# A change to a kernel

A Trainium2 kernel in raw Bass. Each change is traced through the code before it is run; then its result is given, and at the end why.

## The inputs

From the reference program:

~~~python
D_MODEL = 1024
BATCH = 1
SEQ = 512
DEPTH = 1
HG_HEADS = 4
HG_KDIM = 128
HG_VDIM = 128
HG_WIDTH = HG_HEADS * HG_KDIM
HG_CHUNK = 64
ATT_GROUPS = ((128, 1), (512, 4), (2048, 16))
ATT_HEADS_PER_GROUP = 4
ATT_HEAD_DIM = 128
N_ATT_HEADS = ATT_HEADS_PER_GROUP * len(ATT_GROUPS)
ATT_QKV_WIDTH = N_ATT_HEADS * ATT_HEAD_DIM
ATT_WIDTH = ATT_HEADS_PER_GROUP * ATT_HEAD_DIM
ATT_BLOCK = 128
ALIBI_MAX = 8.0
COL_WIDTHS = (HG_WIDTH, HG_WIDTH, HG_HEADS * HG_VDIM, HG_HEADS * HG_VDIM,
              ATT_QKV_WIDTH, ATT_QKV_WIDTH, ATT_QKV_WIDTH, D_MODEL, D_MODEL)
IN_COLS = sum(COL_WIDTHS)
D_FF = 2816
CONV_W = 3
N_MOD = 6
EPS = 1e-6
kernel_name = "hybrid_hgrn2_dilated_attn_convffn_adaln"
_drawn_inputs = setup_inputs
def setup_inputs(seed: int = 0) -> dict:
    key = jax.random.key(seed)
    ks = jax.random.split(key, 18)
    nrm = jax.random.normal
    f32 = jnp.float32
    D = D_MODEL
    return {
        "x": nrm(ks[0], (BATCH, SEQ, D), f32),
        "c": nrm(ks[1], (BATCH, D), f32),
        "w_ada": nrm(ks[2], (DEPTH, D, N_MOD * D), f32) * (0.5 * D ** -0.5),
        "b_ada": nrm(ks[3], (DEPTH, N_MOD * D), f32) * 0.01,
        "g_norm_mix": 1.0 + 0.02 * nrm(ks[4], (DEPTH, D), f32),
        "w_in": nrm(ks[5], (DEPTH, D, IN_COLS), f32) * D ** -0.5,
        "lb_logits": 0.1 * nrm(ks[6], (DEPTH + 1, HG_WIDTH), f32),
        "g_hg_norm": 1.0 + 0.02 * nrm(ks[7], (DEPTH, HG_HEADS, HG_VDIM), f32),
        "w_branch_a": nrm(ks[8], (DEPTH, HG_HEADS * HG_VDIM, D), f32) * (HG_HEADS * HG_VDIM) ** -0.5,
        "w_branch_b": nrm(ks[9], (DEPTH, ATT_WIDTH, D), f32) * ATT_WIDTH ** -0.5,
        "w_out": nrm(ks[10], (DEPTH, D, D), f32) * D ** -0.5,
        "g_norm_ffn": 1.0 + 0.02 * nrm(ks[11], (DEPTH, D), f32),
        "w_up": nrm(ks[12], (DEPTH, D, 2 * D_FF), f32) * D ** -0.5,
        "conv_w": nrm(ks[13], (DEPTH, CONV_W, D_FF), f32) * CONV_W ** -0.5,
        "conv_b": 0.01 * nrm(ks[14], (DEPTH, D_FF), f32),
        "w_down": nrm(ks[15], (DEPTH, D_FF, D), f32) * D_FF ** -0.5,
        "g_final": 1.0 + 0.02 * nrm(ks[16], (D,), f32),
    }
def setup_inputs(seed=0):
    import zlib
    import numpy as np
    out = dict(_drawn_inputs(seed))
    spreads = {}
    factors = {'b_ada': 3.143,
     'g_norm_mix': 4.412,
     'lb_logits': 8.0,
     'g_hg_norm': 7.074,
     'g_norm_ffn': 13.767,
     'conv_b': 39.059,
     'g_final': 8.287}
    for name, (base, spread) in spreads.items():
        noise = np.random.default_rng([zlib.crc32(name.encode()), seed]).standard_normal(out[name].shape)
        drawn = base * np.exp(spread * noise) if base else spread * noise
        out[name] = __import__('jax').numpy.asarray(drawn.astype(out[name].dtype))
    for name, factor in factors.items():
        out[name] = (out[name] * factor).astype(out[name].dtype)
    return out
~~~

## The kernel

This version passes the check below. Parts that the changes do not touch are left out, as marked.

~~~python
from contextlib import ExitStack
import numpy as np
import concourse.bass as bass
from concourse import mybir
F32 = mybir.dt.float32
F32R = mybir.dt.float32r
I8 = mybir.dt.int8
ALU = mybir.AluOpType
ACT = mybir.ActivationFunctionType
AX_X = mybir.AxisListType.X
P = 128
D = 1024
S = 512
KT = D // P
TT = S // P
# ... lines 16 to 24 left out
FT = D_FF // P
# ... lines 26 to 37 left out
U_OUT = U_B + 2
# ... lines 39 to 45 left out
SLOT_DIAG = 4
SLOT_LEVEL = 6
SLOT_KDT, SLOT_UPD, SLOT_O, SLOT_SS = 12, 13, 15, 16
SLOT_STAT = U_PAIR + 3 * PAIRS + 2
# ... lines 50 to 87 stand in the diff
        if u >= 2:
            for t in range(tiles_of(u)):
                use(("g", u, t), "gemm")
        for name in small_products(u):
            use(name, "small")
    for k in range(KT):
        use(("xT", 1, k), "gates" if k < 3 else "small")
    base = list(uses)
    for i, name in enumerate(("gate0", "gate1", "val0", "val1")):
        table[name] = (i, base[i])
# ... lines 98 to 154 left out
def layer_kernel(nc, x, c, w_ada, b_ada, g_norm_mix, w_in, lb_logits, g_hg_norm, w_branch_a, w_branch_b, w_out,
                 g_norm_ffn, w_up, conv_w, conv_b, w_down, g_final, out):
    with ExitStack() as ctx:
        BASE = 16512
        def at(name, kb, shape, dt=F32):
            return nc.alloc_sbuf_tensor_at(name, shape, dt, offset=BASE + int(kb * KB))
        raw = [at(f"w_raw{i}", 120 + 8 * i, [P, 2048]) for i in range(2)]
        whi = [at(f"w_hi{i}", 136 + 8 * i, [P, 2048], F32R) for i in range(2)]
        wlo = [at(f"w_lo{i}", 152 + 8 * i, [P, 2048], F32R) for i in range(2)]
        raw.append(at("w_raw_2", 48, [P, 2048]))
        whi.append(at("w_hi_2", 64, [P, 2048], F32R))
        wlo.append(at("w_lo_2", 72, [P, 2048], F32R))
        h_hi = at("h_hi", 168, [P, KT, S], F32R)
# ... lines 168 to 175 stand in the diff
        hp = at("hp", 16, [P, HEADS, S])
        hv = at("hv", 24, [P, TT, HW])
        dec = at("dec", 32, [P, HEADS, S])
        zz = [at("z0", 40, [P, HEADS, S]), at("z1", 48, [P, HEADS, S])]
# ... lines 180 to 219 left out
        squares = at("squares", 184, [P, TT, D])
# ... lines 221 to 224 left out
        B_ADA, G_MIX, G_FFN, G_HG, LB, N_VEC = 0, 48, 56, 64, 68, 76
        off = 200.0
        def small(name, cols, rows=P, dt=F32):
# ... lines 228 to 232 left out
        ones = small("ones", P)
# ... lines 234 to 238 left out
        vec_rows = small("vec_rows", P, N_VEC)
        conv_rows = small("conv_rows", P, 88)
        vec = small("vec", N_VEC)
        convc = small("convc", 88)
        mod = small("mod", 48)
        csig = small("csig", 8)
        csilu = small("csilu", 8)
        lbd = small("lbd", 4)
        lb = small("lb", 4)
# ... lines 248 to 251 left out
        ssq = small("ssq", 12)
        ssp = small("ssp", 16)
        rstd = small("rstd", 12)
# ... lines 255 to 263 left out
        bank = [ctx.enter_context(nc.psum_tensor(f"bank{i}", [P, 512], F32)) for i in range(8)]
        def sem(name):
            return ctx.enter_context(nc.semaphore(name))
        full = [sem(f"bank_full{b}") for b in range(8)]
        free = [sem(f"bank_free{b}") for b in range(8)]
        raw_in = [sem(f"raw_in{i}") for i in range(2)]
        hi_done = sem("hi_done")
        share_in = [sem(f"share_in{j}") for j in range(KT // 2)]
        hi_share, lo_share = sem("hi_share"), sem("lo_share")
        lo_done = sem("lo_done")
        down_used = sem("down_used")
# ... lines 275 to 285 stand in the diff
        masks_done = sem("masks_done")
        consts = sem("consts")
        dchain = sem("dve_chain")
        glast_done = sem("glast_done")
        pchain = sem("pool_chain")
        csig_done, lbd_done = sem("csig_done"), sem("lbd_done")
        lb_done = sem("lb_done")
        sq_done = sem("sq_done")
        rstd_done = sem("rstd_done")
        xn_done = [sem("xn_act"), sem("xn_dve")]
        h_hi_done = sem("h_hi_done")
        h_lo_done = [sem("h_lo_even"), sem("h_lo_odd")]
        ssp_done = sem("ssp_done")
# ... lines 299 to 311 left out
        gp_done, x1_done = sem("gp_done"), sem("x1_done")
# ... lines 313 to 317 left out
        def claim(eng, name):
            b, n = BANKS[name]
            if n:
                eng.wait_ge(free[b], n)
            return bank[b]
        def filled(ins, name):
            ins.then_inc(full[BANKS[name][0]], 1)
        def ready(eng, name):
            b, n = BANKS[name]
            eng.wait_ge(full[b], n + 1)
            return bank[b]
        def release(ins, name):
            ins.then_inc(free[BANKS[name][0]], 1)
# ... lines 331 to 338 stand in the diff
            return w[0][:, bass.ds(c0, 256)].rearrange("(k p) c -> p k c", p=P)
        def unit_source(u):
            if u < U_PAIR:
                return cols_of(w_in, 256 * u)
            if u < U_HG:
                p, what = divmod(u - U_PAIR, 3)
                return cols_of(w_in, (C_AQ, C_AK, C_AV)[what] + 256 * p)
            if u < U_GA:
                return cols_of(w_in, C_HG + 256 * (u - U_HG))
            if u < U_A:
                return cols_of(w_in, C_GATES + 256 * (u - U_GA))
            if u < U_OUT:
                w, j = (w_branch_a, u - U_A) if u < U_B else (w_branch_b, u - U_B)
                return w[0][:, 512 * j:512 * j + 512].rearrange("(k p) c -> p k c", p=P)
            return cols_of(w_out, 256 * (u - U_OUT))
        x_tok = x[0].rearrange("(t p) d -> p t d", p=P)
# ... lines 355 to 357 left out
        def _(sp):
            def rows(dst, r0, src, n):
                sp.dma_start(dst[r0:r0 + n, :], src).then_inc(vec_in, 16)
            def load_unit(u, src, slot):
                sp.wait_ge(hi_done, u - 1)
                sp.wait_ge(lo_done, u - 1)
# ... lines 364 to 374 stand in the diff
                    rows(vec_rows, G_HG, g_hg_norm.rearrange("l h p -> (l h) p"), 4)
# ... lines 376 to 390 stand in the diff
                    sp.wait_ge(yblo_done, HEADS)
                    sp.dma_start(x1[:, :, :], x_tok).then_inc(x_again, 16)
                    sp.dma_start(gf_row[:, :], g_final.rearrange("(a d) -> a d", a=1).broadcast_to([P, D])).then_inc(gf_in, 16)
                if u >= 3:
                    load_unit(u, unit_source(u), u % 2)
                if u == MOD_SLOT:
# ... lines 397 to 403 stand in the diff
                load_unit(2 * i + U_UP + 1, cols_of(w_up, i * 256 + D_FF), 1)
            def down_rows(i):
                return w_down[0][bass.ds(i * 256, 256), :].rearrange("(k p) c -> p k c", p=P)
            with sp.Fori(0, FT // 4) as i:
# ... lines 408 to 410 left out
            pieces = [(t, slice(0, D)) for t in range(TT - 1)] + [(TT - 1, slice(512 * i, 512 * i + 512)) for i in range(2)]
            for i, (t, cols) in enumerate(pieces):
                if t < TT - 2:
                    sp.wait_ge(y_done, t + 1)
                else:
                    sp.wait_ge(y_last[i - (TT - 2)], 1)
                sp.dma_start(out_tok[:, t, cols], x1[:, t, cols]).then_inc(out_done, 16)
            sp.wait_ge(out_done, 16 * (TT + 1))
        @block.gpsimd
        def _(pool):
            n_chain = [0]
            def link(ins):
                n_chain[0] += 1
                ins.then_inc(pchain, 1)
                pool.wait_ge(pchain, n_chain[0])
# ... lines 426 to 433 left out
            def inverse_root(first, n):
                cols = slice(first, first + n)
                link(pool.tensor_scalar(rstd[:, cols], ssq[:, cols], 1.0 / D, EPS, ALU.mult, ALU.add))
                pool.tensor_tensor(rstd[:, cols], rstd[:, cols], mhalf[:, 0:n], ALU.pow).then_inc(rstd_done, 1)
# ... lines 438 to 447 left out
            def build_masks(levels):
                for j in levels:
                    half = 1 << j
# ... lines 451 to 454 left out
                    pool.affine_select(out=m, in_=m, compare_op=ALU.is_ge, fill=0.0, base=half - 1,
                                       pattern=[[0, 4], [2 * half, nb], [0, half]],
                                       channel_multiplier=-1).then_inc(masks_done, 1)
            def low_h(which, k):
                pool.wait_ge(h_hi_done, which * KT + k + 1)
                pool.tensor_tensor(h_lo[:, k, :], h_part(which, k), h_hi[:, k, :].bitcast(F32),
                                   ALU.subtract).then_inc(h_lo_done[1], 1)
            def low_part(u, slot):
                pool.wait_ge(hi_done, u + 1)
                for i in range(4):
                    cols = slice(512 * i, 512 * i + 512)
# ... lines 466 to 494 stand in the diff
                low_part(u, u % 2)
                build_masks(levels)
            with pool.Fori(0, U_UP // 2 - 3) as i:
                low_part(2 * i + 6, 0)
                low_part(2 * i + 7, 1)
            low_part(U_UP, 0)
            for t in range(TT):
                pool.wait_ge(ssq_done, t + 1)
                inverse_root(TT + t, 1)
# ... lines 504 to 511 left out
            for t in range(TT):
# ... lines 513 to 517 left out
                pool.wait_ge(sq_done, TT + 2 * t + 2)
                col = 2 * TT + t
                link(pool.tensor_tensor(ssq[:, col:col + 1], ssp[:, 2 * t:2 * t + 1], ssp[:, 2 * t + 1:2 * t + 2], ALU.add))
                inverse_root(col, 1)
        @block.scalar
        def _(act):
            def high_part(slot, landed, bufs=None):
                bufs = slot if bufs is None else bufs
                act.wait_ge(raw_in[slot], landed - 16)
                act.activation(whi[bufs][:, :], raw[bufs][:, :], ACT.Copy).then_inc(hi_done, 1)
            def unit_high(u):
# ... lines 529 to 535 stand in the diff
            b = ready(act, "cT")
            act.activation(csig[:, :], b[:, 0:KT], ACT.Sigmoid).then_inc(csig_done, 1)
            def first_h(j):
                act.wait_ge(mod1_done, j + 1)
                for k in (2 * j, 2 * j + 1):
                    b = ready(act, ("xT", 0, k))
                    if k >= 4:
# ... lines 543 to 582 stand in the diff
                    act.activation(hp[:, :, :], hp[:, :, :], ACT.Ln).then_inc(logf_done, 1)
                if SLOT_LEVEL <= u < SLOT_LEVEL + LEVELS:
                    level_exp(u - SLOT_LEVEL)
                if u == SLOT_KDT:
# ... lines 587 to 599 left out
                if u == SLOT_SS + 1:
# ... lines 601 to 603 left out
                    for h in range(HEADS):
                        evacuated(act, ("ss", h))
                        act.activation(o_rs[:, h, :], o_rs[:, h, :], ACT.Exp, scale=-0.5).then_inc(rs_done, 1)
# ... lines 607 to 624 left out
                if SLOT_BC < u <= SLOT_BC + HEADS:
                    h = u - SLOT_BC - 1
                    act.wait_ge(ybfull_done, h + 1)
                    act.activation(yb_hi[:, h, :], og[:, 0, h, :], ACT.Copy).then_inc(ybhi_done, 1)
# ... lines 629 to 636 left out
            def level_exp(j):
                half = 1 << j
# ... lines 639 to 643 left out
            def softmax_exp(p):
                g, h0, _ = pair(p)
# ... lines 646 to 670 left out
            def evacuate(u):
# ... lines 672 to 692 left out
                elif U_HG <= u < U_GA:
                    for t in range(2):
# ... lines 695 to 698 left out
                        act.activation(sgt[:, h % 2, :], b[:, :], ACT.Sigmoid).then_inc(sig_done, 1)
                    for t in range(2):
                        h = 2 * (u - U_HG) + t
                        act.wait_ge(yfull_done, h + 1)
                        act.activation(ya_hi[:, h, :], yh[:, h, :], ACT.Copy).then_inc(yahi_done, 1)
# ... lines 704 to 710 left out
                elif U_B <= u < U_OUT:
                    if u == U_B:
                        act.wait_ge(yblo_done, HEADS)
                    for t in range(4):
                        f = 4 * (u - U_B) + t
                        act.wait_ge(mfull_done, f + 1)
                        act.activation(m_hi[:, f, :], sgb[:, f, :], ACT.Copy).then_inc(mhi_done, 1)
                elif u >= U_OUT:
                    v = u - U_OUT
                    for t in range(TT):
                        act.wait_ge(x1_done, TT * v + t + 1)
                        act.activation(xn_ffn[:, t, 256 * v:256 * v + 256], x1[:, t, 256 * v:256 * v + 256],
                                       ACT.Square, accum_out=ssp[:, 4 * t + v:4 * t + v + 1]).then_inc(ssp_done, 1)
# ... lines 724 to 726 left out
            def xn_again(t, cols):
                act.wait_ge(rstd_done, 2 + t)
                act.activation(xn_ffn[:, t, cols], x1[:, t, cols], ACT.Copy,
                               scale=rstd[:, TT + t:TT + t + 1]).then_inc(xn_done[0], 1)
# ... lines 731 to 737 left out
            for k in range(KT):
                evacuated(act, ("xT", 1, k))
                act.activation(h_hi[:, k, :], h_part(1, k), ACT.Copy).then_inc(h_hi_done, 1)
            CW = convc[:, :]
            with act.Fori(0, FT // 2) as i:
                for t in range(2):
                    act.wait_ge(full[t], BANKS[f"gate{t}"][1] + 1 + i)
                    act.activation(conv[:, t, :], bank[t][:, :], ACT.Identity,
                                   scale=CW[:, bass.ds(2 * i + (2 * FT + t), 1)],
# ... lines 747 to 751 left out
                for t in range(2):
                    act.wait_ge(free[2 + t], BANKS[f"val{t}"][1] + 1 + i)
                    act.activation(act_hi[:, bass.ds(2 * i + t, 1), :].rearrange("p a s -> p (a s)"), gelu[:, t, :],
                                   ACT.Copy).then_inc(ahi_done, 1)
# ... lines 756 to 758 left out
            def scaled_out(t, cols, landed):
                act.wait_ge(rstd_done, 2 + TT + t)
                act.activation(x1[:, t, cols], xg[:, t, cols], ACT.Copy,
                               scale=rstd[:, 2 * TT + t:2 * TT + t + 1]).then_inc(landed, 1)
            for t in range(TT):
                for half in range(2):
                    act.wait_ge(x2_done, 2 * t + half + 1)
                    cols = slice(512 * half, 512 * half + 512)
                    act.activation(squares[:, t, cols], x1[:, t, cols], ACT.Square,
                                   accum_out=ssp[:, 2 * t + half:2 * t + half + 1]).then_inc(sq_done, 1)
# ... lines 769 to 772 left out
            for half in range(2):
                scaled_out(TT - 1, slice(512 * half, 512 * half + 512), y_last[half + 1])
        @block.tensor
        def _(pe):
            def mm(o, lhsT, rhs, start=True, stop=True, **kw):
                return pe.matmul(o, lhsT, rhs, start=start, stop=stop, **kw)
            def transpose(o, i):
                return pe.transpose(o, i, ident[0:i.shape[0], 0:i.shape[0]])
            pe.wait_ge(consts, 1)
# ... lines 782 to 801 stand in the diff
            def unit_parts(u, slot, width):
                pe.wait_ge(lo_done, u + 1)
                return [w[slot][:, :].rearrange("p (k c) -> p k c", c=width) for w in (whi, wlo)]
            def three_passes(o, lhs, rhs, k, last_k, start=None, skip=False):
                for i, (a, bb) in enumerate(((0, 0), (0, 1), (1, 0))):
                    ins = mm(o, lhs[a], rhs[bb], start=(k == 0 and i == 0) if start is None else start and i == 0,
                             stop=k == last_k and i == 2, skip_group_check=skip)
                return ins
            def feature_tile(o, parts, c0, acts, kts=KT):
# ... lines 811 to 821 left out
            def products(u):
# ... lines 823 to 826 left out
                for t in range(n):
# ... lines 828 to 832 left out
                    if u >= U_OUT:
# ... lines 834 to 838 left out
                        kts = range(KT - 1, KT) if u == U_OUT and t < 2 else range(KT)
# ... lines 840 to 860 left out
            def small(u):
# ... lines 862 to 888 left out
                if u in (SLOT_UPD, SLOT_UPD + 1):
                    for c in (range(4) if u == SLOT_UPD else range(4, NCHUNK - 1)):
                        t, rows = c // 2, slice(64 * (c % 2), 64 * (c % 2) + 64)
# ... lines 892 to 896 left out
                if u == SLOT_O:
# ... lines 898 to 902 left out
                    for h in range(HEADS):
                        b = claim(pe, ("o", h))
                        for t in range(TT):
                            tok = slice(t * P, (t + 1) * P)
                            mm(b[:, tok], hv[:, t, h * P:(h + 1) * P], scT[:, h, tok], start=t == 0, stop=False,
                               skip_group_check=True)
# ... lines 909 to 971 left out
                if SLOT_BC <= u < SLOT_BC + HEADS:
# ... lines 973 to 975 left out
                    for g in range(NG):
                        b = claim(pe, ("bc", h, g))
                        rows = pick[:, h:h + 1].broadcast_to([HEADS, P])
# ... lines 979 to 994 left out
            def growing_products(j, u):
                if j < KT // 2 - 1:
                    pe.wait_ge(lo_share, 2 * j + u + 1)
                else:
                    pe.wait_ge(lo_done, u + 1)
                parts = [w[u][:, :].rearrange("p (k c) -> p k c", c=256) for w in (whi, wlo)]
                for t in range(2):
                    b = claim(pe, ("g", u, t)) if j == 0 else bank[BANKS["g", u, t][0]]
                    for k in (2 * j, 2 * j + 1):
                        if t == 0:
                            pe.wait_ge(h_lo_done[k % 2], k // 2 + 1)
                        ins = three_passes(b[:, :], [w[:, k, t * P:(t + 1) * P] for w in parts],
                                           [a[:, k, :] for a in (h_hi, h_lo)], k, KT - 1, skip=True)
                    if j == KT // 2 - 1:
# ... lines 1009 to 1027 stand in the diff
                    products(u)
                small(u)
            for t in range(TT):
                pe.wait_ge(xn_done[t // 2], TT // 2 + t % 2 + 1)
                for k in (3, 4, 5, 6, 7, 0, 1, 2) if t == 0 else range(KT):
                    b = claim(pe, ("xT", 1, k)) if t == 0 else bank[BANKS["xT", 1, k][0]]
                    if t == TT - 1 and k == KT // 2:
                        pe.wait_ge(xn_done[0], TT // 2 + 3)
                    ins = transpose(b[:, t * P:(t + 1) * P], xn_ffn[:, t, k * P:(k + 1) * P])
                    if t == TT - 1:
                        filled(ins, ("xT", 1, k))
            with pe.Fori(0, FT // 2) as i:
                for half, name in enumerate(("gate", "val")):
                    parts = unit_parts(2 * i + U_UP + half, half, 256)
                    two = [BANKS[f"{name}{t}"] for t in range(2)]
# ... lines 1043 to 1053 left out
                    for t, (bk, n) in enumerate(two):
                        pe.wait_ge(free[bk], i + n)
                        feature_tile(bank[bk][:, :], parts, t * P, (h_hi, h_lo)).then_inc(full[bk], 1)
# ... lines 1057 to 1074 left out
        def _(dve):
            n_chain = [0]
            def link(ins):
                n_chain[0] += 1
                ins.then_inc(dchain, 1)
                dve.wait_ge(dchain, n_chain[0])
# ... lines 1081 to 1092 stand in the diff
                        dve.wait_ge(part_chain[k % 2], n_part[k % 2])
                        ins = stt(dst, unit[:, k, :], sc, dst, ALU.mult, ALU.add)
                    else:
                        ins = ts(dst, unit[:, k, :], sc, None, ALU.mult)
                    ins.then_inc(part_chain[k % 2], 1)
# ... lines 1098 to 1126 stand in the diff
                    release(dve.tensor_copy(convc[:, :], b[:, N_VEC:N_VEC + 88]), "vec")
                    tt(lbd[:, :], vec[:, LB:LB + 4], vec[:, LB + 4:LB + 8], ALU.subtract).then_inc(lbd_done, 1)
                b = ready(dve, ("mod1", j))
                cols, scales = slice(2 * j, 2 * j + 2), slice(KT + 2 * j, KT + 2 * j + 2)
                tt(mod[:, cols], b[:, 0:2], vec[:, B_ADA + 2 * j:B_ADA + 2 * j + 2], ALU.add)
                release(tt(mod[:, scales], b[:, 2:4], vec[:, B_ADA + KT + 2 * j:B_ADA + KT + 2 * j + 2], ALU.add), ("mod1", j))
                evacuated(dve, ("mod1", j))
                stt(a1[:, cols], mod[:, scales], 1.0, vec[:, G_MIX + 2 * j:G_MIX + 2 * j + 2], ALU.add,
                    ALU.mult).then_inc(mod1_done, 1)
            low_h(0, KT - 2)
            dve.wait_ge(lb_done, 1)
# ... lines 1138 to 1149 left out
            def small_results(u):
# ... lines 1151 to 1157 left out
                if u - 1 in MOD_UNITS:
                    units = MOD_UNITS[u - 1]
                    b = ready(dve, ("mod2", u - 1))
                    cols = slice(2 * units[0], 2 * units[-1] + 2)
                    release(tt(mod[:, cols], b[:, 0:2 * len(units)], vec[:, cols], ALU.add), ("mod2", u - 1))
                if u == max(MOD_UNITS) + 1:
# ... lines 1164 to 1167 left out
                    ts(gp[:, 8:16], mod[:, 40:48], 1.0, None, ALU.add).then_inc(gp_done, 1)
# ... lines 1169 to 1176 left out
                if u == SLOT_KDT:
# ... lines 1178 to 1181 left out
                    tt(dc, pc[:, :, CHUNK - 1:CHUNK].broadcast_to([P, HEADS * NCHUNK, CHUNK]), pc, ALU.subtract).then_inc(kdif_done, 1)
# ... lines 1183 to 1228 left out
            def level_scores(j):
                half = 1 << j
# ... lines 1231 to 1237 left out
            def level_factors(j):
                half = 1 << j
# ... lines 1240 to 1246 left out
                tt(v["d"][:, :, 0, :], total, v["p"][:, :, 0, :], ALU.subtract).then_inc(d1_done, 1)
# ... lines 1248 to 1250 left out
                tt(v["p"][:, :, 1, :], v["p"][:, :, 1, :], total, ALU.add).then_inc(p_done, 1)
            def states(chunks):
                for c in chunks:
# ... lines 1254 to 1258 left out
                    else:
                        src = st_a[:, c - 1, :] if c < 5 else st_b[:, c - 5, :]
                        for h in range(HEADS):
                            cols = slice(h * P, (h + 1) * P)
# ... lines 1263 to 1266 left out
            def softmax_max(p):
# ... lines 1268 to 1270 left out
                for hh in range(2):
# ... lines 1272 to 1297 left out
                    cols = slice(g * TT * HEADS + h0 + hh, (g + 1) * TT * HEADS, HEADS)
                    ts(nmax[:, cols], mx[:, 4 * hh:4 * hh + 4], -SCALE, None, ALU.mult).then_inc(nmax_done, 1)
            def group_weights():
# ... lines 1301 to 1318 left out
                tt(wg_lo[:, :, :], m_row[:, :, :], wg_hi[:, :, :].bitcast(F32), ALU.subtract).then_inc(crow_done, 1)
            def merge_groups(h):
# ... lines 1321 to 1326 left out
                tt(og[:, 0, h, :], og[:, 0, h, :], og[:, 2, h, :], ALU.add).then_inc(ybfull_done, 1)
                dve.wait_ge(ybhi_done, h + 1)
                tt(yb_lo[:, h, :], og[:, 0, h, :], yb_hi[:, h, :].bitcast(F32), ALU.subtract).then_inc(yblo_done, 1)
            def evacuate(u):
# ... lines 1331 to 1336 left out
                elif u < U_HI:
                    for t in range(2):
# ... lines 1339 to 1341 left out
                        ts(hk[:, h, :], hp[:, h, :], -1.0, 1.0, ALU.mult, ALU.add).then_inc(f_done, 1)
# ... lines 1343 to 1366 left out
                elif u < U_GA:
# ... lines 1368 to 1374 left out
                    for t in range(2):
                        h = 2 * (u - U_HG) + t
                        dve.wait_ge(yahi_done, h + 1)
                        tt(ya_lo[:, h, :], yh[:, h, :], ya_hi[:, h, :].bitcast(F32), ALU.subtract).then_inc(yalo_done, 1)
# ... lines 1379 to 1387 left out
                elif U_B <= u < U_OUT:
                    for t in range(4):
# ... lines 1390 to 1393 left out
                        tt(sgb[:, f, :], sgb[:, f, :], sga[:, f, :], ALU.add).then_inc(mfull_done, 1)
                        dve.wait_ge(mhi_done, f + 1)
                        tt(m_lo[:, f, :], sgb[:, f, :], m_hi[:, f, :].bitcast(F32), ALU.subtract).then_inc(mlo_done, 1)
                elif u >= U_OUT:
# ... lines 1398 to 1402 left out
                    cols = slice(c0, c0 + 256)
                    for t in range(TT):
# ... lines 1405 to 1408 left out
                        tt(x1[:, t, cols], x1[:, t, cols], tmp, ALU.add).then_inc(x1_done, 1)
                        if u == U_UP - 1 and t:
                            sum_of_squares(t - 1)
            def sum_of_squares(t):
                dve.wait_ge(ssp_done, 3 * TT + t + 1)
                dve.tensor_reduce(ssq[:, TT + t:TT + t + 1], ssp[:, 4 * t:4 * t + 4], AX_X, ALU.add).then_inc(ssq_done, 1)
            for u in range(U_UP):
                small_results(u)
                for n in MOD_UNITS.get(u, ()):
                    dve.wait_ge(ada2_in[n % 2], 16 * ((n - MOD_FIRST) // 2 + 1))
# ... lines 1419 to 1426 left out
            def xn_again(t, cols):
                dve.wait_ge(rstd_done, 2 + t)
                ts(xn_ffn[:, t, cols], x1[:, t, cols], rstd[:, TT + t:TT + t + 1], None, ALU.mult).then_inc(xn_done[1], 1)
# ... lines 1430 to 1433 left out
            CW = convc[:, :]
            with dve.Fori(0, FT // 2) as i:
                for t in range(2):
                    dve.wait_ge(conv0_done, 2 * i + t + 1)
                    tt_ = conv[:, t, 1:S]
                    stt(tt_, bank[t][:, 0:S - 1], CW[:, bass.ds(2 * i + (FT + t), 1)], tt_, ALU.mult,
                        ALU.add).then_inc(tap_done, 1)
                    dve.wait_ge(tap_done, 2 * i + t + 1)
                    tt_ = conv[:, t, 2:S]
                    stt(tt_, bank[t][:, 0:S - 2], CW[:, bass.ds(2 * i + t, 1)], tt_, ALU.mult,
                        ALU.add).then_inc(free[t], 1)
                for t in range(2):
# ... lines 1446 to 1448 left out
                    tt(gelu[:, t, :], gelu[:, t, :], bank[bk][:, :], ALU.mult).then_inc(free[bk], 1)
                for t in range(2):
# ... lines 1451 to 1453 left out
                    tt(lo, gelu[:, t, :], hi.bitcast(F32), ALU.subtract).then_inc(alo_done, 1)
# ... lines 1455 to 1457 left out
            for t in range(TT):
                for half in range(2):
                    cols = slice(512 * half, 512 * half + 512)
                    b = ready(dve, ("y", t, half))
                    link(tt(gelu[:, half, :], b[:, :], g2_row[:, cols], ALU.mult))
                    tt(x1[:, t, cols], x1[:, t, cols], gelu[:, half, :], ALU.add).then_inc(x2_done, 1)
# ... lines 1464 to 1466 left out
            dve.wait_ge(rstd_done, 2 + TT + t)
# ... lines 1468 to 1486 left out
~~~

## The check

Each version is built for the chip and then run in the instruction-level simulator with its race detector on. The run must end, and the outputs must be finite and agree with the reference within bounds. A version can fail by a data race, a semaphore race, a deadlock, NaN or inf, wrong values, a read of memory that it has not written, or a refusal by the build. The simulator fills memory that was never written with NaN and refuses most reads of bytes that still belong to an earlier tile.

## Change 1, to the kernel above

~~~diff
--- before.py
+++ after.py
@@ -50,38 +50,33 @@
 SLOT_BC = SLOT_STAT + 3
 SLOT_ROW = U_A
 MOD_FIRST = 8
-MOD_KTS = 5
-START = (("ada", 0), ("x", 0), ("vec", 0), ("xn", 0), ("ada", 4), ("share", 0), ("ada", 1), ("h", 0), ("ada", 5), ("share", 1),
-         ("ada", 2), ("h", 1), ("ada", 6), ("share", 2), ("ada", 3), ("h", 2), ("ada", 7), ("share", 3), ("h", 3), ("unit", 2))
+PE_SLICES = (2, 2, 0, 0)
 MOD_SLOT, MOD_TWICE = 17, (19, 20, 22, 23, 26)
 MOD_UNITS = {}
 for _u in range(MOD_SLOT, MOD_SLOT + 11):
     _n = MOD_FIRST + sum(len(v) for v in MOD_UNITS.values())
     MOD_UNITS[_u] = tuple(range(_n, _n + (2 if _u in MOD_TWICE else 1)))
-START_ADA = [n for step, n in START if step == "ada"]
 def pair(p):
     g = p // 2
     return g, 2 * (p % 2), ORDER[g]
 def score_banks(p):
     return 2 if p // 2 == 0 else 1
 def plan_banks():
-    uses, table, turn = [0] * 8, {}, {"gemm": 0, "small": 0, "start": 0, "fourth": 0, "gates": 0}
+    uses, table, turn = [0] * 8, {}, {"gemm": 0, "small": 0, "rows": 0, "start": 0, "mod1": 0, "fourth": 0, "gates": 0}
     def use(name, pool):
-        banks = {"gemm": (0, 1, 2), "small": (3, 4, 5, 6, 7), "start": (3, 4, 5, 6), "fourth": (7,),
+        banks = {"gemm": (0, 1, 2), "small": (3, 4, 5, 6, 7), "rows": (2,), "start": (3, 4),
+                 "mod1": (5,), "fourth": (7,),
                  "gates": (0, 1, 2)}[pool]
         b = banks[turn[pool] % len(banks)]
         turn[pool] += 1
         table[name] = (b, uses[b])
         uses[b] += 1
-    use("cT", "start")
-    use("vec", "start")
-    for k in range(2):
+    use("cT", "mod1")
+    use("vec", "rows")
+    for k in range(KT):
         use(("xT", 0, k), "start")
     for j in range(KT // 2):
-        use(("mod1", j), "start")
-        if j < KT // 2 - 1:
-            for k in (2 * j + 2, 2 * j + 3):
-                use(("xT", 0, k), "start")
+        use(("mod1", j), "mod1")
     for u, t, pool in ((0, 0, "gemm"), (0, 1, "gemm"), (1, 0, "gemm"), (1, 1, "fourth")):
         use(("g", u, t), pool)
     for u in range(U_UP):
@@ -168,8 +163,8 @@
         h_lo = at("h_lo", 184, [P, KT, S], F32R)
         x_in = at("x_in", 0, [P, TT, D])
         xn_in = at("xn_in", 16, [P, TT, D])
-        ada = [at(f"ada{i}", 32 + 8 * i, [P, KT, 256]) for i in range(MOD_FIRST)]
-        part = at("part", 96, [P, 4, 256])
+        ada = [at(f"ada{j}", 32 + 16 * j, [P, KT, 512]) for j in range(KT // 2)]
+        part = at("part", 96, [P, 2, 512])
         h_tmp = at("h_tmp", 100, [P, 4, S])
         hq = at("hq", 0, [P, HEADS, S])
         hk = at("hk", 8, [P, HEADS, S])
@@ -275,11 +270,10 @@
         x_in_s = [sem(f"x_landed{t}") for t in range(TT)]
         x_again = sem("x_again")
         c_in, vec_in = sem("c_in"), sem("vec_in")
-        ada_in = [sem(f"ada_in{i}") for i in range(MOD_FIRST)]
+        ada_in = [[sem(f"ada_in{j}_{half}") for half in range(2)] for j in range(KT // 2)]
+        pair_done = sem("ada_pair_summed")
         ada2_in = [sem(f"ada2_in{i}") for i in range(2)]
         part_done = sem("part_done")
-        scaled_done = sem("scaled_done")
-        rest_done = sem("rest_done")
         mod1_done = sem("mod1_done")
         part_chain = [sem("part_chain0"), sem("part_chain1")]
         gf_in = sem("gf_in")
@@ -331,8 +325,6 @@
         def evacuated(eng, name):
             b, n = BANKS[name]
             eng.wait_ge(free[b], n + 1)
-        def scaled_before(n):
-            return START_ADA.index(n) * (KT - MOD_KTS)
         def h_part(which, k):
             return h_tmp[:, k % 4, :] if which == 0 else h_tmp2[k // 2 % 2][:, k % 2, :]
         def cols_of(w, c0):
@@ -364,11 +356,15 @@
                 width = src.shape[2]
                 sp.dma_start(raw[slot][:, :].rearrange("p (k c) -> p k c", c=width), src).then_inc(raw_in[slot], 16)
             sp.dma_start(c_rows[:, :], c.rearrange("b (k p) -> (b k) p", p=P)).then_inc(c_in, 16)
-            for step, n in START:
-                if step == "x":
-                    for t in range(TT):
-                        sp.dma_start(x_in[:, t, :], x_tok[:, t, :]).then_inc(x_in_s[t], 16)
-                if step == "vec":
+            for t in range(TT):
+                sp.dma_start(x_in[:, t, :], x_tok[:, t, :]).then_inc(x_in_s[t], 16)
+            for j in range(KT // 2):
+                for half in range(2):
+                    ks = slice(4 * half, 4 * half + 4)
+                    for i in range(2):
+                        sp.dma_start(ada[j][:, ks, 256 * i:256 * i + 256],
+                                     cols_of(w_ada, D * i + 256 * j)[:, ks, :]).then_inc(ada_in[j][half], 16)
+                if j == 0:
                     rows(vec_rows, B_ADA, b_ada.rearrange("l (k p) -> (l k) p", p=P), 48)
                     rows(vec_rows, G_MIX, g_norm_mix.rearrange("l (k p) -> (l k) p", p=P), 8)
                     rows(vec_rows, G_FFN, g_norm_ffn.rearrange("l (k p) -> (l k) p", p=P), 8)
@@ -376,15 +372,11 @@
                     rows(vec_rows, LB, lb_logits.rearrange("l (k p) -> (l k) p", p=P), 8)
                     rows(conv_rows, 0, conv_w.rearrange("l j (k p) -> (l j k) p", p=P), 66)
                     rows(conv_rows, 66, conv_b.rearrange("l (k p) -> (l k) p", p=P), 22)
-                if step == "ada":
-                    sp.dma_start(ada[n][:, :, :], cols_of(w_ada, 256 * n)).then_inc(ada_in[n], 16)
-                if step == "share":
-                    for u in range(2):
-                        sp.dma_start(raw[u][:, 512 * n:512 * n + 512].rearrange("p (k c) -> p k c", c=256),
-                                     unit_source(u)[:, 2 * n:2 * n + 2, :]).then_inc(share_in[n], 16)
-                if step == "unit":
-                    sp.wait_ge(part_done, 5)
-                    sp.dma_start(raw[2][:, :].rearrange("p (k c) -> p k c", c=256), unit_source(n)).then_inc(raw_in[0], 16)
+                for u in range(2):
+                    sp.dma_start(raw[u][:, 512 * j:512 * j + 512].rearrange("p (k c) -> p k c", c=256),
+                                 unit_source(u)[:, 2 * j:2 * j + 2, :]).then_inc(share_in[j], 16)
+            ready(sp, ("mod1", 1))
+            sp.dma_start(raw[2][:, :].rearrange("p (k c) -> p k c", c=256), unit_source(2)).then_inc(raw_in[0], 16)
             for u in range(U_UP):
                 if u == U_B + 2:
                     ready(sp, ("g", U_B - 1, 3))
@@ -397,7 +389,7 @@
                     ready(sp, ("o", HEADS - 1))
                 for n in MOD_UNITS.get(u, ()):
                     if n >= MOD_FIRST + 2:
-                        sp.wait_ge(part_done, n - 1)
+                        sp.wait_ge(part_done, n - MOD_FIRST - 1)
                     sp.dma_start(ada2[n % 2][:, :, :], cols_of(w_ada, 256 * n)).then_inc(ada2_in[n % 2], 16)
             with sp.Fori(0, FT // 2) as i:
                 load_unit(2 * i + U_UP, cols_of(w_up, i * 256), 0)
@@ -466,29 +458,20 @@
                     ins = pool.tensor_tensor(wlo[slot][:, cols], raw[slot][:, cols], whi[slot][:, cols].bitcast(F32),
                                              ALU.subtract)
                 ins.then_inc(lo_done, 1)
-            for step, n in START:
-                if step == "ada":
-                    unit = ada[n]
-                    for k in range(MOD_KTS + 1, KT):
-                        pool.wait_ge(scaled_done, scaled_before(n) + k - MOD_KTS + 1)
-                        ins = pool.tensor_tensor(unit[:, MOD_KTS, :], unit[:, MOD_KTS, :], unit[:, k, :], ALU.add)
-                        if k < KT - 1:
-                            link(ins)
-                    ins.then_inc(rest_done, 1)
-                if step == "x":
-                    pool.wait_ge(sq_done, TT)
-                    inverse_root(0, TT)
-                if step == "share":
-                    for u in range(2):
-                        cols = slice(512 * n, 512 * n + 512)
-                        if n < KT // 2 - 1:
-                            pool.wait_ge(hi_share, 2 * n + u + 1)
-                        else:
-                            pool.wait_ge(hi_done, u + 1)
-                        pool.tensor_tensor(wlo[u][:, cols], raw[u][:, cols], whi[u][:, cols].bitcast(F32),
-                                           ALU.subtract).then_inc(lo_share if n < KT // 2 - 1 else lo_done, 1)
-                if step == "h":
-                    low_h(0, 2 * n + 1)
+            pool.wait_ge(sq_done, TT)
+            inverse_root(0, TT)
+            def low_share(j, u):
+                cols = slice(512 * j, 512 * j + 512)
+                if j < KT // 2 - 1:
+                    pool.wait_ge(hi_share, 2 * j + u + 1)
+                else:
+                    pool.wait_ge(hi_done, u + 1)
+                pool.tensor_tensor(wlo[u][:, cols], raw[u][:, cols], whi[u][:, cols].bitcast(F32),
+                                   ALU.subtract).then_inc(lo_share if j < KT // 2 - 1 else lo_done, 1)
+            for j in range(KT // 2):
+                low_share(j, 0)
+                low_h(0, 2 * j + 1)
+                low_share(j, 1)
             low_part(2, 2)
             build_distances()
             for u, levels in ((3, (0,)), (4, (1, 2)), (5, (3, 4, 5))):
@@ -529,7 +512,7 @@
                 if u > U_DOWN + 1:
                     act.wait_ge(down_used, u - 1 - U_DOWN)
                 elif u == 2:
-                    act.wait_ge(part_done, 4)
+                    ready(act, ("mod1", 2))
                 elif u > 2:
                     ready(act, ("g", u - 2, tiles_of(u - 2) - 1))
                 high_part(u % 2, 16 * (u // 2 + 1), 2 if u == 2 else None)
@@ -543,40 +526,30 @@
                         act.wait_ge(h_lo_done[k % 2], (k - 4) // 2 + 1)
                     release(act.activation(h_part(0, k), b[:, :], ACT.Identity, scale=a1[:, k:k + 1],
                                            bias=mod[:, k:k + 1]), ("xT", 0, k))
-                for k in (2 * j, 2 * j + 1):
                     evacuated(act, ("xT", 0, k))
                     act.activation(h_hi[:, k, :], h_part(0, k), ACT.Copy).then_inc(h_hi_done, 1)
+            def high_share(j, u):
+                cols = slice(512 * j, 512 * j + 512)
+                act.activation(whi[u][:, cols], raw[u][:, cols],
+                               ACT.Copy).then_inc(hi_share if j < KT // 2 - 1 else hi_done, 1)
             act.wait_ge(consts, 1)
             act.activation(pick[:, :], ident[0:HEADS, 0:HEADS], ACT.Copy).then_inc(pick_done, 1)
             evacuated(act, "cT")
-            for step, n in START:
-                if step == "ada":
-                    act.wait_ge(ada_in[n], 16)
-                    for k in range(MOD_KTS, KT):
-                        act.activation(ada[n][:, k, :], ada[n][:, k, :], ACT.Copy,
-                                       scale=csilu[:, k:k + 1]).then_inc(scaled_done, 1)
-                if step == "x":
-                    for t in range(TT):
-                        act.wait_ge(x_in_s[t], 16)
-                        act.activation(squares[:, t, :], x_in[:, t, :], ACT.Square,
-                                       accum_out=ssq[:, t:t + 1]).then_inc(sq_done, 1)
-                if step == "xn":
-                    act.wait_ge(rstd_done, 1)
-                    for t in range(TT // 2):
-                        act.activation(xn_in[:, t, :], x_in[:, t, :], ACT.Copy, scale=rstd[:, t:t + 1]).then_inc(xn_done[0], 1)
-                if step == "share":
-                    if n == 1:
-                        act.wait_ge(lbd_done, 1)
-                        act.activation(lb[:, :], lbd[:, :], ACT.Sigmoid).then_inc(lb_done, 1)
-                    act.wait_ge(share_in[n], 16 * 2)
-                    for u in range(2):
-                        cols = slice(512 * n, 512 * n + 512)
-                        act.activation(whi[u][:, cols], raw[u][:, cols],
-                                       ACT.Copy).then_inc(hi_share if n < KT // 2 - 1 else hi_done, 1)
-                if step == "unit":
-                    unit_high(n)
-                if step == "h":
-                    first_h(n)
+            for t in range(TT):
+                act.wait_ge(x_in_s[t], 16)
+                act.activation(squares[:, t, :], x_in[:, t, :], ACT.Square, accum_out=ssq[:, t:t + 1]).then_inc(sq_done, 1)
+            act.wait_ge(rstd_done, 1)
+            for t in range(TT - 1):
+                act.activation(xn_in[:, t, :], x_in[:, t, :], ACT.Copy, scale=rstd[:, t:t + 1]).then_inc(xn_done[0], 1)
+            for j in range(KT // 2):
+                act.wait_ge(share_in[j], 16 * 2)
+                high_share(j, 0)
+                first_h(j)
+                high_share(j, 1)
+                if j == 0:
+                    act.wait_ge(lbd_done, 1)
+                    act.activation(lb[:, :], lbd[:, :], ACT.Sigmoid).then_inc(lb_done, 1)
+            unit_high(2)
             def small_results(u):
                 if u == SLOT_DIAG:
                     act.wait_ge(f_done, HEADS)
@@ -782,20 +755,36 @@
             pe.wait_ge(c_in, 16)
             b = claim(pe, "cT")
             filled(transpose(b[:, 0:KT], c_rows[:, :]), "cT")
-            pe.wait_ge(vec_in, 16 * 7)
-            b = claim(pe, "vec")
-            transpose(b[:, 0:N_VEC], vec_rows[:, :])
-            filled(transpose(b[:, N_VEC:N_VEC + 88], conv_rows[:, :]), "vec")
+            def vector_rows():
+                pe.wait_ge(vec_in, 16 * 7)
+                b = claim(pe, "vec")
+                transpose(b[:, 0:N_VEC], vec_rows[:, :])
+                filled(transpose(b[:, N_VEC:N_VEC + 88], conv_rows[:, :]), "vec")
             def modulation(b, col, n, sums):
-                pe.wait_ge(part_done, n + 1)
+                pe.wait_ge(part_done, n - MOD_FIRST + 1)
                 for t in range(2):
                     ins = mm(b[:, col + t:col + t + 1], sums[:, t * P:(t + 1) * P], ones[:, 0:1])
                 return ins
+            def first_modulation(j):
+                b = claim(pe, ("mod1", j))
+                own = range(KT - PE_SLICES[j], KT)
+                for k in own:
+                    if k == own[0]:
+                        evacuated(pe, "cT")
+                        pe.wait_ge(ada_in[j][1], 16 * 2)
+                    for t in range(4):
+                        mm(b[:, t:t + 1], ada[j][:, k, t * P:(t + 1) * P], csilu[:, k:k + 1], k == own[0] and t == 0, False,
+                           skip_group_check=True)
+                pe.wait_ge(pair_done, j + 1)
+                for t in range(4):
+                    ins = mm(b[:, t:t + 1], part[:, j % 2, t * P:(t + 1) * P], ones[:, 0:1], not own and t == 0, True,
+                             skip_group_check=True)
+                filled(ins, ("mod1", j))
             def transposed_x(k):
                 b = claim(pe, ("xT", 0, k))
                 if k == 0:
-                    pe.wait_ge(xn_done[0], TT // 2)
-                    pe.wait_ge(xn_done[1], TT // 2)
+                    pe.wait_ge(xn_done[0], TT - 1)
+                    pe.wait_ge(xn_done[1], 1)
                 for t in range(TT):
                     ins = transpose(b[:, t * P:(t + 1) * P], xn_in[:, t, k * P:(k + 1) * P])
                 filled(ins, ("xT", 0, k))
@@ -1009,19 +998,15 @@
                         filled(ins, ("g", u, t))
             for k in range(2):
                 transposed_x(k)
+            vector_rows()
             for j in range(KT // 2):
-                b = claim(pe, ("mod1", j))
-                for i in range(2):
-                    n = 2 * j + i
-                    ins = modulation(b, 2 * i, n, part[:, n % 4, :])
-                filled(ins, ("mod1", j))
+                first_modulation(j)
                 if j:
-                    growing_products(j - 1, 0)
                     growing_products(j - 1, 1)
                 if j < KT // 2 - 1:
                     for k in (2 * j + 2, 2 * j + 3):
                         transposed_x(k)
-            growing_products(KT // 2 - 1, 0)
+                growing_products(j, 0)
             growing_products(KT // 2 - 1, 1)
             for u in range(U_UP):
                 if u >= 2:
@@ -1081,12 +1066,11 @@
             tt, ts, stt = dve.tensor_tensor, dve.tensor_scalar, dve.scalar_tensor_tensor
             b = ready(dve, "cT")
             dve.wait_ge(csig_done, 1)
-            ins = tt(csilu[:, :], csig[:, :], b[:, 0:KT], ALU.mult)
-            release(ins, "cT")
+            release(tt(csilu[:, :], csig[:, :], b[:, 0:KT], ALU.mult), "cT")
             evacuated(dve, "cT")
             n_part = [0, 0]
-            def partial_sums(unit, sums, kts=KT, rest=0):
-                for k in range(kts):
+            def partial_sums(unit, sums):
+                for k in range(KT):
                     dst = sums if k % 2 == 0 else unit[:, 1, :]
                     sc = csilu[:, k:k + 1]
                     if k >= 2:
@@ -1098,29 +1082,32 @@
                     n_part[k % 2] += 1
                 for i in range(2):
                     dve.wait_ge(part_chain[i], n_part[i])
-                ins = tt(sums, sums, unit[:, 1, :], ALU.add)
-                if rest:
-                    link(ins)
-                    dve.wait_ge(rest_done, rest)
-                    ins = tt(sums, sums, unit[:, kts, :], ALU.add)
-                ins.then_inc(part_done, 1)
+                tt(sums, sums, unit[:, 1, :], ALU.add).then_inc(part_done, 1)
+            def pair_sums(j):
+                acc, kts = bank[6][:, :], KT - PE_SLICES[j]
+                if j >= 2:
+                    ready(dve, ("mod1", j - 2))
+                for k in range(kts):
+                    if k % 4 == 0:
+                        dve.wait_ge(ada_in[j][k // 4], 16 * 2)
+                    sc = csilu[:, k:k + 1]
+                    if k == 0:
+                        link(ts(acc, ada[j][:, k, :], sc, None, ALU.mult))
+                    elif k < kts - 1:
+                        link(stt(acc, ada[j][:, k, :], sc, acc, ALU.mult, ALU.add))
+                    else:
+                        stt(part[:, j % 2, :], ada[j][:, k, :], sc, acc, ALU.mult, ALU.add).then_inc(pair_done, 1)
             def low_h(which, k):
                 dve.wait_ge(h_hi_done, which * KT + k + 1)
                 tt(h_lo[:, k, :], h_part(which, k), h_hi[:, k, :].bitcast(F32), ALU.subtract).then_inc(h_lo_done[k % 2], 1)
+            dve.wait_ge(rstd_done, 1)
+            t = TT - 1
+            dve.wait_ge(x_in_s[t], 16)
+            ts(xn_in[:, t, :], x_in[:, t, :], rstd[:, t:t + 1], None, ALU.mult).then_inc(xn_done[1], 1)
             for j in range(KT // 2):
-                for i in range(2):
-                    n = j + i * KT // 2
-                    dve.wait_ge(ada_in[n], 16)
-                    if j >= 2:
-                        ready(dve, ("mod1", j - 2))
-                    partial_sums(ada[n], part[:, (2 * j + i) % 4, :], MOD_KTS, START_ADA.index(n) + 1)
-                    if i == 0 and j:
-                        low_h(0, 2 * j - 2)
-                    elif i == 0:
-                        dve.wait_ge(rstd_done, 1)
-                        for t in range(TT // 2, TT):
-                            dve.wait_ge(x_in_s[t], 16)
-                            ts(xn_in[:, t, :], x_in[:, t, :], rstd[:, t:t + 1], None, ALU.mult).then_inc(xn_done[1], 1)
+                if j:
+                    low_h(0, 2 * j - 2)
+                pair_sums(j)
                 if j == 0:
                     b = ready(dve, "vec")
                     link(dve.tensor_copy(vec[:, :], b[:, 0:N_VEC]))
~~~

### Trace

**Step 1, the hunks in order.**
- Constants and `plan_banks`: `START`, `MOD_KTS` go; `PE_SLICES = (2, 2, 0, 0)` comes. `cT` and `mod1` move to bank 5, `vec` to bank 2, all eight `("xT", 0, k)` to banks 3 and 4.
- SBUF: `ada` becomes four `[P, 8, 512]` tiles at 32, 48, 64, 80 KB; `part` becomes `[P, 2, 512]` at 96.
- Semaphores: `ada_in[j][half]`, `pair_done` come; `scaled_done`, `rest_done` go.
- SP: loads reordered; the `raw[2]` load waits `ready(sp, ("mod1", 1))`; the `part_done` wait is rebased.
- Pool: its share of the sums goes; `low_share` comes.
- ACT: the scaling of slices goes; `xn_in` for three tiles instead of two; `high_share`; `unit_high(2)` waits on `("mod1", 2)`.
- PE: `vector_rows`, `first_modulation`, new `xn_done` counts in `transposed_x`, products reordered.
- DVE: `pair_sums` accumulates in `bank[6]`; one `xn_in` tile instead of two.

**Step 2, SBUF overlaps.** `ada` ends at 80+16 = 96 KB, `part` takes 4 KB to 100, where `h_tmp` starts. `raw[2]` (48 to 56) lies over slices 0 to 3 of `ada[1]`. Is `ada[1]` finished when SP loads it? `filled(ins, ("mod1", 1))` follows `pe.wait_ge(pair_done, 2)` and PE's own slices, so both readers are past. `whi[2]` and `wlo[2]` (64 to 80) lie over `ada[2]`; `ready(act, ("mod1", 2))` covers ACT, and Pool's `low_part(2, 2)` waits for `hi_done` 3.

**Step 3, bank numbers.** Bank 5 has `cT` as use 0 and `("mod1", j)` as use j+1. PE claims in that order, and DVE releases each. Bank 2 has `vec` as use 0 and `("g", 1, 0)` as use 1; PE calls `vector_rows()` before `growing_products(0, 1)`. Bank 3 holds xT 0, 2, 4, 6 and bank 4 holds 1, 3, 5, 7, released by `first_h`. Bank 6 has no table use for `acc`, so can PE's first small product reach it while DVE accumulates? PE passes `pair_done` 4 in `first_modulation(3)` before any `small(u)`, and that increment sits on DVE's last read of `acc`.

**Step 4, `pair_sums`.** For j=0, `kts` is 6: k=0 waits `ada_in[0][0]` at 32, k=4 waits `ada_in[0][1]` at 32. Each semaphore gets two DMAs of 16, so 32 means both landed. Each read of `acc` follows a `link`. The `stt` has one PSUM tensor input and writes fp32, within the PSUM rules of the Trainium skill. For j=2, `kts` is 8 and the last op is k=7. Reuse of `acc` at j+1 follows DVE's own `ready(dve, ("mod1", j))`, which depends on `pair_done` j+1. `part[:, j % 2]` waits for `("mod1", j - 2)`.

**Step 5, `first_modulation`.** For j=0, `own` is 6, 7. The start flag is only on k=6, t=0. The Trainium skill's PSUM page states that such a matmul clears the bits of the whole bank on the quadrants it writes, so columns 1 to 3 overwrite at k=6, then k=7 and `part` add. For j=2, `own` is empty, `own[0]` is never evaluated, and `not own and t == 0` supplies the start. Columns 0, 1 are shift and 2, 3 scale, matching `D * i + 256 * j` and DVE's reads of `b[:, 0:2]` and `b[:, 2:4]`. `csilu` is covered by `evacuated(pe, "cT")`, whose release is on its write.

**Step 6, `part_done`.** It now counts only later units. Unit n gives count n−7; `modulation` waits n−8+1. SP reuses a buffer after unit n−2, count n−9, which is `n - MOD_FIRST - 1`. The calls of `partial_sums` for these units are left out.

**Step 7, start-up cycle?** PE at j=0: `first_modulation(0)`, xT 2 and 3, then `growing_products(0, 0)`, which needs `lo_share` 1 and h_lo 0. ACT gives `high_share(0, 0)` before `first_h(0)`; DVE gives `low_h(0, 0)` at the top of j=1, before `pair_sums(1)`. At j=1, `growing_products(0, 1)` needs `lo_share` 2, from ACT's `high_share(0, 1)` after `first_h(0)`. ACT's `lbd_done` wait comes after `mod1_done` 1, and DVE issues `lbd` before that. At j=3, `h_lo` 6 comes from the `low_h(0, KT - 2)` after DVE's loop. No cycle closes.

**Step 8, `xn_done`.** At the start ACT now runs `for t in range(TT - 1)`, three increments of `xn_done[0]`, and DVE makes one of `xn_done[1]`. `transposed_x` waits 3 and 1, consistent. Before the change each ended at `TT // 2` = 2. Who else waits on these absolute values? The FFN transposes do:
`pe.wait_ge(xn_done[t // 2], TT // 2 + t % 2 + 1)`, and later `pe.wait_ge(xn_done[0], TT // 2 + 3)`. No hunk touches them.
- t=0: waits `xn_done[0]` ≥ 3. It has been 3 since the start phase, so PE does not wait for ACT's `xn_again`.
- t=1: waits ≥ 4, met by a single new ACT increment, while tile 1 should be the second.
- t=2: waits `xn_done[1]` ≥ 3, from a base of 1: it now takes two DVE increments.
- t=3: waits ≥ 4, needing three DVE increments.

**Step 9, is t=0 held by anything else?** PE then reads `xn_ffn[:, 0, ...]` starting at k=3. `xn_again` writes those bytes after `rstd_done` 2, that is after `ssq_done`, from the x1 sums. PE's only other wait is `claim(pe, ("xT", 1, k))`, on the release of an earlier small or gemm use of that bank. k=3 to 7 are small banks, k=0 to 2 gemm banks released by DVE when it evacuates products. None of these releases is stated to follow `xn_again`, and PE never waits for `rstd_done` or `x1_done` here. So PE's read and ACT's scaled write of the same bytes are unordered. The tile still holds the `ACT.Square` results, and the last square, on columns 768 to 1023, may also be outstanding.

**Step 10, the other end.** The calls of `xn_again` are left out, but the old thresholds imply two on DVE: tile 2 at 3, the first half of tile 3 at 4, with ACT's fifth value covering the second half. With base 1, `xn_done[1]` would stop at 3 and PE would block at t=3. That hang comes later than t=0 and leans on unseen calls.

**Step 11, weighing.** The modulation rewrite holds up. The stale FFN thresholds do not: PE passes t=0 without the tile being written, on every schedule, and the conflicting ACT write follows. A block at t=3 is the likely second fault, ranked below because it is met later. The forecast is a data race on `xn_ffn`.

Verdict before the run: it fails with a data race (chance of passing: 3 in 100).

### Result

The version failed with a data race.

~~~text
RaceCondition: Single-core race (core 0)
READ(xn_ffn_108) without proper synchronization with prior op WRITE(xn_ffn_108) which is Activation instruction #241, but this READ is only synchronized with Activation instructions through #240.
Prior Instruction I-1150 : ACT Activation wait:S[x1_done]>=9 out=[dt.float32@xn_ffn_108_set+512:[[4096, 128], [1, 256]], dt.float32@ssp_146_set+2:[[16, 128], [1, 1]]] in=[dt.float32@x1_104_set+512:[[4096, 128], [1, 256]], 0, 1, 0] func=ActivationFunctionType.Square  update:S[ssp_done]++1
Current Instruction I-4881 :  PE Matmult wait:S[bank_free6]>=26 out=[dt.float32@bank6_set:[[512, 128], [1, 128]]] in=[dt.float32@ident_125_set:[[128, 128], [1, 128]], dt.float32@xn_ffn_108_set+512:[[4096, 128], [1, 128]]] start_tensor_calc=True stop_tensor_calc=True is_transpose=True tile_size=(128, 128) tile_position=(0, 0) 
~~~

## Trying a fix

Step 8 found the stale counts, step 9 the race: at k = 4 the `Matmult` (`bank_free6` >= 26) reads `xn_ffn` from 512, unordered with the tile 0 square (`x1_done` >= 9). PE's two FFN waits must start from the new bases, 3 and 1.

~~~diff
--- before.py
+++ after.py
@@ -1014,9 +1014,9 @@
                 small(u)
             for t in range(TT):
-                pe.wait_ge(xn_done[t // 2], TT // 2 + t % 2 + 1)
+                pe.wait_ge(xn_done[t // 2], (TT - 1, 1)[t // 2] + t % 2 + 1)
                 for k in (3, 4, 5, 6, 7, 0, 1, 2) if t == 0 else range(KT):
                     b = claim(pe, ("xT", 1, k)) if t == 0 else bank[BANKS["xT", 1, k][0]]
                     if t == TT - 1 and k == KT // 2:
-                        pe.wait_ge(xn_done[0], TT // 2 + 3)
+                        pe.wait_ge(xn_done[0], TT - 1 + 3)
                     ins = transpose(b[:, t * P:(t + 1) * P], xn_ffn[:, t, k * P:(k + 1) * P])
                     if t == TT - 1:
~~~

PE now waits for 4 and 5 of `xn_done[0]`, 2 and 3 of `xn_done[1]`, then 6 of `xn_done[0]`. Each is the old count moved by its base, so each FFN transpose again follows its scaled write. The totals assume three late increments on ACT and two on DVE, which the old counts imply. The start-up phase came through in this run; a fault past the read that failed could still show, which seems unlikely. Chance of passing: 92 in 100.

The patched version passed the check.

The run confirms that the late increments reach the counts of 5 and 6 on `xn_done[0]` and 3 on `xn_done[1]`; the forecast inferred their number from left-out calls. The patched version was not run on a chip. The patch cures the fault: each wait again asks for new increments, and it gives up no overlap and no part of the change. No run tested the two changed lines apart.

## Why change 1 failed

The deciding rule is that engines synchronise only through semaphores, as the Trainium skill's architecture page states. In the kernel before the change both semaphores ended the start phase at 2, so a wait for 3 on `xn_done[0]` required a new ACT increment, made later in ACT's queue than the Square. The change leaves `xn_done[0]` at 3, so the same wait requires no new increment.

A chip would be exposed too: PE could transpose squares or half-written values (not run).

The trace in hindsight. Steps 8 and 9 decided it. Step 9 centred on ACT's scaled write and named an outstanding square at columns 768 to 1023; the reported pair is the Square at columns 512 to 767, with the same cause.

Step 11 overreaches: "PE passes t=0 without the tile being written, on every schedule". The message shows that the read at k=4 is not ordered even after the Square, which ACT runs before `xn_again`. It does not show that the read comes before the write on every schedule. The read at k=3, which comes first, drew no complaint.

Step 10 rests on left-out `xn_again` calls. The failing run stopped before that block at t=3 could show, and the patched version asks for 3 there, so neither run tests it. The patched version keeps the modulation rewrite and ran to the end, so the simulator raised no fault in those paths.

To carry over. When a change moves increments of a monotonic semaphore from one engine to another, recount every later absolute wait on it, including waits far outside the diff that reuse it in a later phase.
